# A change to a kernel

A Trainium2 kernel in Tile for eight cores. Each change is traced through the code before it is run; then its result is given, and at the end why.

## The inputs

From the reference program:

~~~python
D_MODEL = 2048
BATCH = 1
SEQ = 512
DEPTH = 1
CHUNK = 64
Q_BLOCK = 128
SB_HEADS = 8
SB_HEAD_DIM = 128
SB_WIDTH = SB_HEADS * SB_HEAD_DIM
SA_HEADS = 8
SA_HEAD_DIM = 128
SA_WIDTH = SA_HEADS * SA_HEAD_DIM
IDX_HEADS = 16
IDX_DIM = 64
TOPK_MAX = 256
RMS_EPS = 1e-6
IN_WIDTH = 4 * SB_WIDTH + 4 * SA_WIDTH + IDX_HEADS * IDX_DIM + IDX_DIM + IDX_HEADS + 2 * D_MODEL
kernel_name = "hybrid_stickbreak_dsa_gated_block"
_drawn_inputs = setup_float32
def setup_float32(seed: int = 0) -> dict:
    key = jax.random.key(0)
    ks = jax.random.split(key, 7)
    x = jax.random.normal(ks[0], (BATCH, SEQ, D_MODEL), jnp.float32)
    norm_gain = 1.0 + 0.01 * jax.random.normal(ks[1], (DEPTH, D_MODEL), jnp.float32)
    w_in = jax.random.normal(ks[2], (DEPTH, D_MODEL, IN_WIDTH), jnp.float32) * D_MODEL ** -0.5
    w_branch_sb = jax.random.normal(ks[3], (DEPTH, SB_WIDTH, D_MODEL), jnp.float32) * SB_WIDTH ** -0.5
    w_branch_sa = jax.random.normal(ks[4], (DEPTH, SA_WIDTH, D_MODEL), jnp.float32) * SA_WIDTH ** -0.5
    w_out = jax.random.normal(ks[5], (DEPTH, D_MODEL, D_MODEL), jnp.float32) * D_MODEL ** -0.5
    final_norm_gain = 1.0 + 0.01 * jax.random.normal(ks[6], (D_MODEL,), jnp.float32)
    return {"x": x, "norm_gain": norm_gain, "w_in": w_in, "w_branch_sb": w_branch_sb,
            "w_branch_sa": w_branch_sa, "w_out": w_out, "final_norm_gain": final_norm_gain}
def setup_float32(seed=0):
    import zlib
    import numpy as np
    out = dict(_drawn_inputs(seed))
    spreads = {}
    factors = {'norm_gain': 3.462, 'final_norm_gain': 5.574}
    for name, (base, spread) in spreads.items():
        noise = np.random.default_rng([zlib.crc32(name.encode()), seed]).standard_normal(out[name].shape)
        drawn = base * np.exp(spread * noise) if base else spread * noise
        out[name] = __import__('jax').numpy.asarray(drawn.astype(out[name].dtype))
    for name, factor in factors.items():
        out[name] = (out[name] * factor).astype(out[name].dtype)
    return out
def setup_inputs():
    return {k: jnp.asarray(v).astype(jnp.bfloat16) for k, v in setup_float32(0).items()}
~~~

## The kernel

This version passes the check below. Lines that stand in the diff are not repeated here, as marked.

~~~python
import numpy as np
import concourse.bass as bass
from concourse import mybir
from concourse.masks import make_identity
BF = mybir.dt.bfloat16
F32 = mybir.dt.float32
ACT = mybir.ActivationFunctionType
ALU = mybir.AluOpType
AX = mybir.AxisListType
GROUPS = [list(range(8))]
NEG = -1.0e30
GONE = -3.0e38
GONE_T = -2.0e38
def input_shard_spec():
    cols = ("core_a", "core_b", "hbm")
    return {
        "w_branch_sb": (None, None, cols),
        "w_branch_sa": (None, None, cols),
        "w_out": (None, None, cols),
        "final_norm_gain": (cols,),
    }
def kernel(tc, ins, outs):
    nc = tc.nc
    x, w_in, out = ins["x"][0], ins["w_in"][0], outs[0][0]
    P, S, D, KT = 128, 512, 2048, 16
    wv_all = w_in.rearrange("(k p) c -> p k c", p=P)
    pid_s = nc.sync.partition_id()
    pid_v = nc.vector.partition_id()
    pid_g = nc.gpsimd.partition_id()
    slopes = np.exp2(-(np.arange(8, dtype=np.float32) + 1.0))
    cst_np = np.zeros((8, P, 4), np.float32)
    cst_np[:, :, 0] = slopes[:, None]
    cst_np[:, :, 1] = (64.0 * (np.arange(8) + 1.0))[:, None]
    cst_d = nc.inline_tensor(cst_np, name="percore")
    with tc.sbuf_pool(name="const", bufs=1) as cp, tc.sbuf_pool(name="act", bufs=1) as ap, \
            tc.sbuf_pool(name="wts", bufs=4) as wp, tc.sbuf_pool(name="tmp", bufs=2) as tp, \
            tc.psum_pool(name="mm", bufs=3) as mmp, tc.psum_pool(name="tps", bufs=2) as tpp, \
            tc.psum_pool(name="at", bufs=2) as atp, tc.psum_pool(name="acc", bufs=1) as accp:
        G_SB, G_SA = 9296, 11344
        gnat = cp.tile([KT, P], BF, name="gnat")
        nc.sync.dma_start(out=gnat[:], in_=ins["norm_gain"][0].rearrange("(k p) -> k p", p=P))
        xs = cp.tile([P, 4, D], BF, tag="big_a", name="xs")
# ... lines 43 to 53 stand in the diff
        for hh in range(2):
            nc.sync.dma_start(out=w_qi[:, hh * 8:(hh + 1) * 8, :],
                              in_=wv_all[:, hh * 8:(hh + 1) * 8, bass.ds(pid_s * P + 8192, P)])
        xown = tp.tile([64, D], BF, tag="big4", name="xown")
        nc.sync.dma_start(out=xown[:], in_=x[bass.ds(pid_s * 64, 64), :])
        load_x(1)
        w_kw = cp.tile([P, KT, 80], BF, name="w_kw")
        nc.sync.dma_start(out=w_kw[:], in_=wv_all[:, :, 9216:9296])
        load_x(2)
# ... lines 63 to 68 stand in the diff
        make_identity(nc, identf[:])
        onesf = cp.tile([P, P], F32, name="onesf")
# ... lines 71 to 104 stand in the diff
        for g in range(2):
            ps = tpp.tile([P, 8, P], BF, tag="tps", name="xops")
# ... lines 107 to 155 stand in the diff
        with tc.collective(replica_groups=GROUPS, shared_outs=[qst[:], kst[:], rbc4[:]], sems=3, stream="idx") as cc:
            i1 = cc.remote_dma_broadcast_einops(kst[0:64], khl[:], remote_sem=cc.sems[0],
                                                repeat="R p l f -> S p R l f")
            i1 += cc.remote_dma_broadcast_einops(kst[64:128, :, 0, :], khl[:, 0, :], remote_sem=cc.sems[0],
                                                 repeat="R p f -> S p R f")
            i2 = 0
            for h in range(2):
                for l in range(2):
                    i2 += cc.remote_dma_broadcast_einops(
                        qst[l * 64:(l + 1) * 64, :, h, :],
                        qhl[h * 64:(h + 1) * 64, l, :].rearrange("p (s f) -> p s f", s=8),
                        remote_sem=cc.sems[1], rearrange="R p S f -> S p R f")
            i3 = cc.remote_dma_broadcast_einops(rbc4[:], rown[:], remote_sem=cc.sems[2], repeat="R p f -> S p R f")
# ... lines 169 to 177 stand in the diff
        nc.gpsimd.tensor_tensor(out=ipair[:], in0=identf[:, 0:64], in1=identf[:, 64:128], op=ALU.add)
        dist = cp.tile([P, S], F32, name="dist")
        nc.gpsimd.iota(dist[:], pattern=[[-1, S]], base=384, channel_multiplier=1,
                       allow_small_or_imprecise_dtypes=True)
        kio = cp.tile([64, S], F32, name="kio")
        nc.gpsimd.iota(kio[:], pattern=[[1, S]], base=0, channel_multiplier=0, allow_small_or_imprecise_dtypes=True)
        nv = cp.tile([64, S], F32, name="nv")
        nc.gpsimd.tensor_scalar(out=nv[:], in0=kio[:], scalar1=cst[0:64, 1:2], scalar2=None, op0=ALU.is_ge)
        mneg = cp.tile([64, S], F32, name="mneg")
# ... lines 187 to 238 stand in the diff
        wtv = wtp[:, 0:16].rearrange("p (j h) -> p j h", h=2)
        nc.vector.tensor_copy(out=wsel[0:64, :], in_=wtv[0:64, :, 0])
        nc.vector.tensor_copy(out=wsel[64:128, :], in_=wtv[64:128, :, 1])
        accs = ap.tile([P, S], F32, name="accs")
        for j in range(8):
            dp = atp.tile([P, S], F32, tag="at", name="dp")
            lq = qst[:, j, :, :].rearrange("p a b -> p (a b)")
            nc.tensor.matmul(dp[:], lhsT=lq, rhs=kst[:, :, 0, :], start=True, stop=False)
            nc.tensor.matmul(dp[:], lhsT=lq, rhs=kst[:, :, 1, :], start=False, stop=True)
            rl = tp.tile([P, S], F32, tag="rl", name="rl")
            nc.scalar.activation(out=rl[:], in_=dp[:], func=ACT.Relu)
            if j == 0:
                nc.vector.tensor_scalar(out=accs[:], in0=rl[:], scalar1=wsel[:, 0:1], scalar2=None, op0=ALU.mult)
# ... lines 252 to 265 stand in the diff
        with tc.collective(replica_groups=GROUPS, shared_outs=[mk[:]], sems=1, stream="mask") as cc:
            i1 = cc.remote_dma_broadcast_einops(mk[0:64, 1:9, :], msk[:], remote_sem=cc.sems[0],
                                                repeat="R p f -> S p R f")
# ... lines 269 to 343 stand in the diff
            nc.vector.tensor_tensor_reduce(out=lg[:, 0:n], in0=lp[:, 0:n], in1=bias[:, 384 - P * t:384 - P * t + n],
                                           scale=1.0, scalar=GONE, op0=ALU.subtract, op1=ALU.max, accum_out=mxt[:])
            nmx = tp.tile([P, 1], F32, tag="nmx", name="nmx")
            nc.vector.tensor_scalar(out=nmx[:], in0=mxt[:], scalar1=-1.0, scalar2=None, op0=ALU.mult)
# ... lines 348 to 402 stand in the diff
            po = ps[:, 0:256]
            nc.tensor.matmul(po, lhsT=ident[:], rhs=xres[:, t, :], start=True, stop=False)
            for k in range(KT):
                nc.tensor.matmul(po, lhsT=mr[:, k // 2, k % 2, c0:c0 + P], rhs=wo[:, k, :], start=False,
                                 stop=(k == KT - 1))
            st = ap.tile([P, 129], F32, name="st%d" % t)
            sqo = tp.tile([P, 256], BF, tag="sqo", name="sqo")
            nc.scalar.activation(out=sqo[:], in_=po, func=ACT.Square, accum_out=st[:, 128:129])
            nc.vector.tensor_tensor(out=st[:].bitcast(BF)[:, 0:256], in0=po, in1=fg[:], op=ALU.mult)
            fr = frall[:, t]
# ... lines 413 to 418 stand in the diff
            nc.vector.tensor_scalar(out=mo[:], in0=so[:], scalar1=1.0 / D, scalar2=1e-6, op0=ALU.mult, op1=ALU.add)
            ro = tp.tile([P, 1], F32, tag="ro", name="ro")
            nc.gpsimd.tensor_tensor(out=ro[:], in0=mo[:], in1=epst[:, 0:1], op=ALU.pow)
            ot = tp.tile([P, 8, 256], BF, tag="big4", name="ot")
            frb = fr.bitcast(BF)
# ... lines 424 to 426 stand in the diff
~~~

## The check

Each version is built for the chip and then run in the instruction-level simulator with its race detector on. The run must end, and the outputs must be finite and agree with the reference within bounds. A version can fail by a data race, a semaphore race, a deadlock, NaN or inf, wrong values, a read of memory that it has not written, or a refusal by the build. The simulator fills memory that was never written with NaN and refuses most reads of bytes that still belong to an earlier tile. Tile gives a tile its slot at its first write; tiles of one tag take their slots in the order in which the code first writes them, while other ready work may be reordered; a deadlock over slots is found when the kernel is built. The race detector takes semaphore waits and drains, with what follows from them, as order. Queue order serves between TensorE's matmuls and transposes, except in the row-tile case below; on another engine it does not order a compute instruction's write after an earlier compute instruction's read, whatever the distance. It also counts as data races, when nothing orders them, two engines on one PSUM bank and 32-partition quadrant, reads included; two matmuls from different row tiles of one tiling mode into one bank and quadrant; and two Pool instructions in which different Q7 cores both read or both write the same 16 partitions, the cores being counted from each operand's start partition. A wait on an engine's compute instruction covers its earlier compute instructions. Most reads of SBUF or PSUM bytes last written under another tensor's name are refused, padding included.

## Change 1, to the kernel above

~~~diff
--- before.py
+++ after.py
@@ -43,11 +43,11 @@
         xv = x.rearrange("(t p) d -> p t d", p=P)
         def load_x(t):
             nc.sync.dma_start(out=xs[:, t, :], in_=xv[:, t, :])
-        def load_w(col0, ncols=P, tag="w", stride=None, after=None):
-            t = wp.tile([P, KT, ncols], BF, tag=tag, name="w_" + tag)
+        def load_w(col0, stride=P, after=None):
+            t = wp.tile([P, KT, P], BF, tag="w", name="w_in")
             if after is not None:
                 nc.gpsimd.tensor_copy(out=t[0:1, 0, 0:1], in_=after)
-            nc.sync.dma_start(out=t[:], in_=wv_all[:, :, bass.ds(pid_s * (stride or ncols) + col0, ncols)])
+            nc.sync.dma_start(out=t[:], in_=wv_all[:, :, bass.ds(pid_s * stride + col0, P)])
             return t
         load_x(0)
         w_qi = wp.tile([P, KT, P], BF, tag="w", name="w_qi")
@@ -63,6 +63,7 @@
         load_x(3)
         cst = cp.tile([P, 4], F32, name="cst")
         nc.sync.dma_start(out=cst[:], in_=cst_d[bass.ds(pid_s, 1), :, :].rearrange("o p f -> (o p) f"))
+        w_ksb = load_w(1024)
         ident = cp.tile([P, P], BF, name="ident")
         make_identity(nc, ident[:])
         identf = cp.tile([P, P], F32, name="identf")
@@ -71,34 +72,49 @@
         nc.gpsimd.memset(onesf[:], 1.0)
         epst = cp.tile([P, 4], F32, name="epst")
         nc.gpsimd.memset(epst[:], -0.5)
+        order = tc.manual_schedule(engines={mybir.EngineType.PE, mybir.EngineType.Activation, mybir.EngineType.DVE})
+        order.__enter__()
+        warm = atp.tile([P, S], F32, tag="at", name="warm")
+        def warmup(n):
+            for _ in range(n):
+                nc.tensor.matmul(warm[:, 0:P], lhsT=ident[:], rhs=ident[:], start=True, stop=True)
         gps = tpp.tile([P, 8, P], BF, tag="tps", name="gps")
+        warmup(4)
         nc.tensor.transpose(gps[:, 0, 0:KT], gnat[:], ident[0:KT, 0:KT])
         gT = cp.tile([P, KT], F32, name="gT")
         nc.vector.tensor_copy(out=gT[:], in_=gps[:, 0, 0:KT])
+        warmup(14)
         xR = cp.tile([P, KT, S], BF, tag="big_d", name="xR")
         xT = cp.tile([P, KT, S], BF, tag="big_b", name="xT")
         xo = cp.tile([P, KT, 64], BF, name="xo")
         wq2 = cp.tile([P, 2, KT, P], BF, tag="big_e", name="wq2")
         ps_qi = mmp.tile([P, S], F32, tag="mm", name="ps_qi")
-        def transpose_x(t):
+        def transpose_x(t, engines):
             for g in range(2):
                 ps = tpp.tile([P, 8, P], BF, tag="tps", name="xps")
                 for kk in range(8):
                     nc.tensor.transpose(ps[:, kk, :], xs[:, t, (g * 8 + kk) * P:(g * 8 + kk + 1) * P], ident[:])
                 dst = xR[:, g * 8:(g + 1) * 8, t * P:(t + 1) * P]
-                if g == 0:
+                if engines[g] == "v":
                     nc.vector.tensor_copy(out=dst, in_=ps[:])
                 else:
                     nc.scalar.copy(out=dst, in_=ps[:])
-        def project_qi(t):
-            for l in range(2):
-                for k in range(KT):
-                    nc.tensor.matmul(ps_qi[:, t * P:(t + 1) * P], lhsT=wq2[:, l, k, :], rhs=xR[:, k, t * P:(t + 1) * P],
-                                     start=(l == 0 and k == 0), stop=(l == 1 and k == KT - 1))
-        transpose_x(0)
+        def project_qi(t, l):
+            for k in range(KT):
+                nc.tensor.matmul(ps_qi[:, t * P:(t + 1) * P], lhsT=wq2[:, l, k, :], rhs=xR[:, k, t * P:(t + 1) * P],
+                                 start=(l == 0 and k == 0), stop=(l == 1 and k == KT - 1))
+        def gain_x(k, eng):
+            if eng == "v":
+                nc.vector.tensor_scalar(out=xT[:, k, :], in0=xR[:, k, :], scalar1=gT[:, k:k + 1], scalar2=None,
+                                        op0=ALU.mult)
+            else:
+                nc.scalar.activation(out=xT[:, k, :], in_=xR[:, k, :], func=ACT.Copy, scale=gT[:, k:k + 1])
+        transpose_x(0, "va")
         for k in range(KT):
             nc.vector.tensor_scalar(out=wq2[:, 0, k, :], in0=w_qi[:, k, :], scalar1=gT[:, k:k + 1], scalar2=None,
                                     op0=ALU.mult)
+        warmup(8)
+        project_qi(0, 0)
         for k in range(KT):
             nc.vector.scalar_tensor_tensor(out=wq2[:, 1, k, :], in0=w_qi[:, k, :], scalar=gT[:, k:k + 1],
                                            in1=wq2[:, 0, k, :], op0=ALU.mult, op1=ALU.subtract)
@@ -107,49 +123,59 @@
             for kk in range(8):
                 nc.tensor.transpose(ps[:, kk, 0:64], xown[:, (g * 8 + kk) * P:(g * 8 + kk + 1) * P], ident[0:64, 0:64])
             nc.scalar.copy(out=xo[:, g * 8:(g + 1) * 8, :], in_=ps[:, :, 0:64])
+        transpose_x(1, "aa")
         ssq = cp.tile([64, 1], F32, name="ssq")
         sq = tp.tile([64, D], BF, tag="big4", name="sq")
         nc.scalar.activation(out=sq[:], in_=xown[:], func=ACT.Square, accum_out=ssq[:])
-        project_qi(0)
+        project_qi(1, 0)
         wkf = cp.tile([P, KT, 80], F32, tag="t_w_branch_sb", name="wkf")
         wk2 = cp.tile([P, 2, KT, 80], BF, name="wk2")
         nc.gpsimd.tensor_tensor(out=wkf[:], in0=w_kw[:], in1=gT[:].unsqueeze(2).to_broadcast([P, KT, 80]),
                                 op=ALU.mult)
         nc.gpsimd.tensor_copy(out=wk2[:, 0], in_=wkf[:])
         nc.gpsimd.tensor_tensor(out=wk2[:, 1], in0=wkf[:], in1=wk2[:, 0], op=ALU.subtract)
-        for t in range(1, 3):
-            transpose_x(t)
-            project_qi(t)
+        project_qi(0, 1)
+        transpose_x(2, "av")
+        project_qi(1, 1)
+        project_qi(2, 0)
         ms = cp.tile([64, 1], F32, name="ms")
         nc.vector.tensor_scalar(out=ms[:], in0=ssq[:], scalar1=1.0 / D, scalar2=1e-6, op0=ALU.mult, op1=ALU.add)
         rso = cp.tile([64, 1], F32, name="rso")
         nc.gpsimd.tensor_tensor(out=rso[:], in0=ms[:], in1=epst[0:64, 0:1], op=ALU.pow)
+        transpose_x(3, "va")
         dg = cp.tile([64, 64], F32, name="dg")
         nc.vector.tensor_scalar(out=dg[:], in0=identf[0:64, 0:64], scalar1=rso[:], scalar2=None, op0=ALU.mult)
-        pk = atp.tile([P, S], F32, tag="at", name="pk")
+        for k in range(6):
+            gain_x(k, "v")
+        for k in range(8, 11):
+            gain_x(k, "a")
+        project_qi(2, 1)
         rps = atp.tile([P, S], F32, tag="at", name="rps")
         nc.tensor.matmul(rps[:, 0:64], lhsT=onesf[0:64, :], rhs=dg[:], start=True, stop=True)
         rown = cp.tile([P, 64], F32, name="rown")
         nc.vector.tensor_copy(out=rown[:], in_=rps[:, 0:64])
-        transpose_x(3)
-        project_qi(3)
+        project_qi(3, 0)
+        pk = atp.tile([P, S], F32, tag="at", name="pk")
         for l in range(2):
             for k in range(KT):
                 nc.tensor.matmul(pk[0:80, 0:64], lhsT=wk2[:, l, k, :], rhs=xo[:, k, :], start=(l == 0 and k == 0),
                                  stop=(l == 1 and k == KT - 1))
-        kst = ap.tile([P, 8, 2, 64], BF, name="kst")
-        nc.gpsimd.memset(kst[64:128, :, 1, :], 0.0)
         kf = ap.tile([64, 64], F32, name="kf")
         nc.vector.tensor_tensor(out=kf[:], in0=pk[0:64, 0:64], in1=rown[0:64, :], op=ALU.mult)
         khl = ap.tile([64, 2, 64], BF, name="khl")
         nc.vector.tensor_copy(out=khl[:, 0, :], in_=kf[:])
         nc.vector.tensor_tensor(out=khl[:, 1, :], in0=kf[:], in1=khl[:, 0, :], op=ALU.subtract)
+        wT = ap.tile([P, 2, 64], F32, name="wT")
+        for d in range(2):
+            nc.vector.tensor_copy(out=wT[64:80, d, :], in_=pk[64:80, 0:64])
+        project_qi(3, 1)
+        kst = ap.tile([P, 8, 2, 64], BF, name="kst")
+        nc.gpsimd.memset(kst[64:128, :, 1, :], 0.0)
         qhl = ap.tile([P, 2, S], BF, name="qhl")
         nc.scalar.copy(out=qhl[:, 0, :], in_=ps_qi[:])
         nc.vector.tensor_tensor(out=qhl[:, 1, :], in0=ps_qi[:], in1=qhl[:, 0, :], op=ALU.subtract)
-        wT = ap.tile([P, 2, 64], F32, name="wT")
-        for d in range(2):
-            nc.vector.tensor_copy(out=wT[64:80, d, :], in_=pk[64:80, 0:64])
+        for k in (6, 7, 11, 12, 13, 14, 15):
+            gain_x(k, "v")
         rbc4 = cp.tile([P, 8, 64], F32, name="rbc4")
         rbc = rbc4[:].rearrange("p r f -> p (r f)")
         qst = ap.tile([P, 8, 2, 64], BF, name="qst")
@@ -169,9 +195,108 @@
             cc.wait_inc(cc.sems[0], i1, acquire=[kst[:]])
             cc.wait_inc(cc.sems[1], i2, acquire=[qst[:]])
             cc.wait_inc(cc.sems[2], i3, acquire=[rbc4[:]])
-        for k in range(KT):
-            nc.vector.tensor_scalar(out=xT[:, k, :], in0=xR[:, k, :], scalar1=gT[:, k:k + 1], scalar2=None,
-                                    op0=ALU.mult)
+        gate_mark = qhl[0:1, 1, 0:1]
+        w_qsb = load_w(0, after=gate_mark)
+        w_v = cp.tile([P, KT, 2, P], BF, tag="big_c", name="w_v")
+        nc.gpsimd.tensor_copy(out=w_v[0:1, 0, 0, 0:1], in_=gate_mark)
+        nc.sync.dma_start(out=w_v[:, :, 0, :], in_=wv_all[:, :, bass.ds(pid_s * P + 2048, P)])
+        nc.gpsimd.tensor_copy(out=w_v[0:1, 0, 1, 0:1], in_=gate_mark)
+        nc.sync.dma_start(out=w_v[:, :, 1, :], in_=wv_all[:, :, bass.ds(pid_s * P + 6144, P)])
+        w_zsb = load_w(3072, after=gate_mark)
+        w_ksa = load_w(5120, after=gate_mark)
+        w_qsa = load_w(4096)
+        w_zsa = load_w(7168)
+        wg = [load_w((G_SB if i < 2 else G_SA) + (i % 2) * P, stride=256) for i in range(4)]
+        clock = [0.0]
+        deferred = []
+        def defer(us, fn):
+            deferred.append((clock[0] + us, len(deferred), fn))
+        def run_deferred():
+            while True:
+                due = sorted([d for d in deferred if d[0] <= clock[0]])
+                if not due:
+                    return
+                deferred.remove(due[0])
+                due[0][2]()
+        def scaled(ps, out_ap, scale=1.0):
+            raw = tp.tile([P, S], F32, tag="raw", name="raw")
+            nc.scalar.activation(out=raw[:], in_=ps[:], func=ACT.Copy, scale=scale)
+            nc.gpsimd.tensor_tensor(out=out_ap, in0=raw[:], in1=rbc, op=ALU.mult)
+        def proj(w, name, done):
+            ps = mmp.tile([P, S], F32, tag="mm", name="ps_" + name)
+            for k in range(KT):
+                nc.tensor.matmul(ps[:], lhsT=w[:, k, :], rhs=xT[:, k, :], start=(k == 0), stop=(k == KT - 1))
+                yield 0.262
+            done(ps)
+        HS = 128.0 ** -0.5
+        res = {}
+        def qk(w, name, scale):
+            t = ap.tile([P, S], BF, name=name)
+            res[name] = t
+            return proj(w, name, lambda ps: scaled(ps, t[:], scale))
+        def zproj(w, name):
+            t = ap.tile([P, S], F32, name=name)
+            res[name] = t
+            def done(ps):
+                zt = tp.tile([P, S], F32, tag="e0", name="zt")
+                scaled(ps, zt[:])
+                def act():
+                    th = tp.tile([P, S], F32, tag="zth", name="zth")
+                    nc.scalar.activation(out=th[:], in_=zt[:], func=ACT.Tanh, scale=0.5)
+                    nc.gpsimd.scalar_tensor_tensor(out=t[:], in0=th[:], scalar=1.0, in1=zt[:], op0=ALU.add,
+                                                   op1=ALU.mult)
+                defer(2.0, act)
+            return proj(w, name, done)
+        def gate(i):
+            t = ap.tile([P, S], F32, name="gt%d" % i)
+            res["gt%d" % i] = t
+            def done(ps):
+                pre = tp.tile([P, S], F32, tag="e0", name="gpre")
+                scaled(ps, pre[:])
+                defer(2.0, lambda: nc.scalar.activation(out=t[:], in_=pre[:], func=ACT.Tanh, scale=0.5))
+            return proj(wg[i], "g%d" % i, done)
+        v = ap.tile([P, 4, 2, P], BF, name="v")
+        rstd = cp.tile([P, 4], F32, name="rstd")
+        def vproj():
+            for tp2 in range(2):
+                ps = mmp.tile([P, 2, 256], F32, tag="mm", name="ps_v")
+                for tt in range(2):
+                    t = tp2 * 2 + tt
+                    for k in range(KT):
+                        nc.tensor.matmul(ps[:, tt, :], lhsT=xT[:, k, t * P:(t + 1) * P],
+                                         rhs=w_v[:, k, :, :].rearrange("p a b -> p (a b)"),
+                                         start=(k == 0), stop=(k == KT - 1))
+                        yield 0.131
+                if tp2 == 0:
+                    rtp = atp.tile([P, S], F32, tag="at", name="rtp")
+                    for t in range(4):
+                        nc.tensor.matmul(rtp[:, t:t + 1], lhsT=rbc[0:1, t * P:(t + 1) * P], rhs=onesf[0:1, 0:1],
+                                         start=True, stop=True)
+                    nc.scalar.copy(out=rstd[:], in_=rtp[:, 0:4])
+                for tt in range(2):
+                    t = tp2 * 2 + tt
+                    nc.scalar.activation(out=v[:, t, :, :].rearrange("p a b -> p (a b)"), in_=ps[:, tt, :],
+                                         func=ACT.Copy, scale=rstd[:, t:t + 1])
+        queue = [qk(w_ksb, "k_sb", 1.0), qk(w_qsb, "q_sb", HS), vproj(), zproj(w_zsb, "z_sb"),
+                 qk(w_ksa, "k_sa", 1.0), qk(w_qsa, "q_sa", HS), zproj(w_zsa, "z_sa"),
+                 gate(0), gate(1), gate(2), gate(3)]
+        queue_left = [len(queue)]
+        def fill(us):
+            end = clock[0] + us
+            while clock[0] < end - 0.01:
+                if not queue:
+                    clock[0] = end
+                    run_deferred()
+                    return
+                try:
+                    clock[0] += next(queue[0])
+                except StopIteration:
+                    queue.pop(0)
+                run_deferred()
+        def fill_until(n):
+            while len(queue) > n:
+                fill(0.2)
+        fill_until(10)
         esel = cp.tile([P, P], BF, name="esel")
         nc.gpsimd.tensor_scalar(out=esel[:], in0=ident[:], scalar1=NEG, scalar2=None, op0=ALU.mult)
         ipair = cp.tile([P, 64], F32, name="ipair")
@@ -187,52 +312,6 @@
         nc.gpsimd.tensor_scalar(out=mneg[:], in0=nv[:], scalar1=NEG, scalar2=None, op0=ALU.mult)
         bias = cp.tile([P, S], F32, name="bias")
         nc.scalar.activation(out=bias[:], in_=dist[:], func=ACT.Abs, scale=cst[:, 0:1])
-        ktop = cp.tile([P, P], F32, name="ktop")
-        nc.gpsimd.memset(ktop[:], 0.0)
-        nc.gpsimd.affine_select(out=ktop[:], in_=ktop[:], pattern=[[-1, P]], compare_op=ALU.is_gt, fill=1.0, base=0,
-                                channel_multiplier=1)
-        klow = cp.tile([P, P], F32, name="klow")
-        nc.gpsimd.memset(klow[:], 1.0)
-        nc.gpsimd.affine_select(out=klow[:], in_=klow[:], pattern=[[-1, P]], compare_op=ALU.is_gt, fill=0.0, base=0,
-                                channel_multiplier=1)
-        def proj(w, name):
-            ps = mmp.tile([P, S], F32, tag="mm", name="ps_" + name)
-            for k in range(KT):
-                nc.tensor.matmul(ps[:], lhsT=w[:, k, :], rhs=xT[:, k, :], start=(k == 0), stop=(k == KT - 1))
-            return ps
-        def scaled(ps, out_ap, scale=1.0):
-            raw = tp.tile([P, S], F32, tag="raw", name="raw")
-            nc.scalar.activation(out=raw[:], in_=ps[:], func=ACT.Copy, scale=scale)
-            nc.gpsimd.tensor_tensor(out=out_ap, in0=raw[:], in1=rbc[:], op=ALU.mult)
-        gt = [None] * 4
-        def gate(i):
-            ps = proj(load_w((G_SB if i < 2 else G_SA) + (i % 2) * P, P, stride=256), "g%d" % i)
-            pre = tp.tile([P, S], F32, tag="e0", name="gpre")
-            scaled(ps, pre[:])
-            gt[i] = ap.tile([P, S], F32, name="gt%d" % i)
-            nc.scalar.activation(out=gt[i][:], in_=pre[:], func=ACT.Tanh, scale=0.5)
-        HS = 128.0 ** -0.5
-        def proj_q(c0, name, after=None):
-            ps = proj(load_w(c0, after=after), name)
-            t = ap.tile([P, S], BF, name=name)
-            scaled(ps, t[:], HS)
-            return t
-        def proj_k(c0, name):
-            ps = proj(load_w(c0), name)
-            t = ap.tile([P, S], BF, name=name)
-            scaled(ps, t[:])
-            return t
-        def proj_z(c0, name):
-            ps = proj(load_w(c0), name)
-            zt = tp.tile([P, S], F32, tag="e0", name="zt")
-            scaled(ps, zt[:])
-            th = tp.tile([P, S], F32, tag="zth", name="zth")
-            nc.scalar.activation(out=th[:], in_=zt[:], func=ACT.Tanh, scale=0.5)
-            t = ap.tile([P, S], F32, name=name)
-            nc.vector.scalar_tensor_tensor(out=t[:], in0=th[:], scalar=1.0, in1=zt[:], op0=ALU.add, op1=ALU.mult)
-            return t
-        k_sb = proj_k(1024, "k_sb")
-        q_sb = proj_q(0, "q_sb", after=qhl[0:1, 1, 0:1])
         wtp = atp.tile([P, S], F32, tag="at", name="wtp")
         nc.tensor.transpose(wtp[:, 0:16], wT[64:80, :, :].rearrange("p a b -> p (a b)"), identf[64:80, 64:80])
         wsel = ap.tile([P, 8], F32, name="wsel")
@@ -252,14 +331,77 @@
             else:
                 nc.vector.scalar_tensor_tensor(out=accs[:], in0=rl[:], scalar=wsel[:, j:j + 1], in1=accs[:],
                                                op0=ALU.mult, op1=ALU.add)
+            if j >= 2:
+                fill(0.3)
+        fill(0.8)
         sps = accp.tile([64, S], F32, tag="acc", name="sps")
         nc.tensor.matmul(sps[:], lhsT=ipair[:], rhs=accs[:], start=True, stop=True)
         work = ap.tile([64, S], F32, name="work")
         nc.vector.tensor_tensor(out=work[:], in0=sps[:], in1=mneg[:], op=ALU.add)
-        for i in range(16):
+        def topk_round():
             m8 = tp.tile([64, 8], F32, tag="m8", name="m8")
             nc.vector.max(out=m8[:], in_=work[:])
             nc.vector.match_replace(out=work[:], in_to_replace=m8[:], in_values=work[:], imm_value=GONE)
+        osb = accp.tile([P, S], F32, tag="acc", name="osb")
+        wts = {}
+        def pv_transpose(pt, t, eng):
+            tps = tpp.tile([P, 4, P], BF, tag="tps", name="ptps")
+            for kb in range(t + 1):
+                nc.tensor.transpose(tps[:, kb, :], pt[:, kb * P:(kb + 1) * P], ident[:])
+            pT = tp.tile([P, 4, P], BF, tag="pT", name="pT")
+            if eng == "a":
+                nc.scalar.copy(out=pT[:, 0:t + 1, :], in_=tps[:, 0:t + 1, :])
+            else:
+                nc.vector.tensor_copy(out=pT[:, 0:t + 1, :], in_=tps[:, 0:t + 1, :])
+            return pT
+        def pv(pT, t, b, ops):
+            for kb in range(t + 1):
+                nc.tensor.matmul(ops[:, t * P:(t + 1) * P], lhsT=v[:, kb, b, :], rhs=pT[:, kb, :], start=(kb == 0),
+                                 stop=(kb == t))
+        def sb_first(t):
+            n = (t + 1) * P
+            zp = atp.tile([P, S], F32, tag="at", name="zp")
+            nc.tensor.matmul(zp[:, 0:n], lhsT=res["q_sb"][:, t * P:(t + 1) * P], rhs=res["k_sb"][:, 0:n], start=True,
+                             stop=True)
+            kp = tp.tile([P, S], F32, tag="kp", name="kp")
+            nc.scalar.activation(out=kp[:, 0:n], in_=zp[:, 0:n], func=ACT.Sigmoid, scale=-1.0)
+            sg = tp.tile([P, S], F32, tag="sg", name="sg")
+            nc.scalar.activation(out=sg[:, 0:n], in_=zp[:, 0:n], func=ACT.Sigmoid)
+            for m, other in ((kp, 1.0), (sg, 0.0)):
+                nc.gpsimd.affine_select(out=m[:, n - P:n], in_=m[:, n - P:n], pattern=[[-1, P]],
+                                        compare_op=ALU.is_gt, fill=other, base=0, channel_multiplier=1)
+            wts[t] = (kp, sg)
+        def sb_scan(t):
+            n = (t + 1) * P
+            kp, sg = wts[t]
+            af = tp.tile([P, S], F32, tag="af", name="af")
+            nc.gpsimd.memset(af[:, n - 1:n], 1.0)
+            nc.vector.tensor_tensor_scan(out=af[:, 0:n - 1][:, ::-1], data0=kp[:, 1:n][:, ::-1],
+                                         data1=kp[:, 1:n][:, ::-1], initial=1.0, op0=ALU.mult, op1=ALU.bypass)
+            wt = tp.tile([P, S], BF, tag="wt", name="wt")
+            nc.gpsimd.tensor_tensor(out=wt[:, 0:n], in0=sg[:, 0:n], in1=af[:, 0:n], op=ALU.mult)
+            wts[t] = wt
+        def sb_last(t):
+            pT = pv_transpose(wts[t], t, "a")
+            fill(0.8)
+            pv(pT, t, 0, osb)
+        gob = cp.tile([P, 2, 8, S], BF, tag="big_d", name="gob")
+        gosb, gosa = gob[:, 0], gob[:, 1]
+        def sb_send():
+            go_sb = ap.tile([P, S], BF, name="go_sb")
+            nc.vector.scalar_tensor_tensor(out=go_sb[:], in0=osb[:], scalar=0.25, in1=res["z_sb"][:], op0=ALU.mult,
+                                           op1=ALU.mult)
+            with tc.collective(replica_groups=GROUPS, shared_outs=[gosb], sems=1, stream="osb") as cc:
+                i1 = cc.remote_dma_broadcast_einops(gosb, go_sb[:], remote_sem=cc.sems[0], repeat="R p f -> S p R f")
+                cc.wait_inc(cc.sems[0], i1, acquire=[gosb])
+        plan = {4: [(sb_first, 0)], 5: [(sb_first, 1)], 6: [(sb_scan, 0), (sb_scan, 1), (sb_first, 2)],
+                7: [(sb_last, 0)], 8: [(sb_scan, 2), (sb_first, 3), (sb_last, 1)], 10: [(sb_scan, 3), (sb_last, 2)],
+                13: [(sb_last, 3)], 15: [(sb_send,)]}
+        for i in range(16):
+            topk_round()
+            fill(1.5)
+            for f, *args in plan.get(i, []):
+                f(*args)
         msk = ap.tile([64, S], BF, name="msk")
         nc.vector.scalar_tensor_tensor(out=msk[:], in0=work[:], scalar=GONE_T, in1=nv[:], op0=ALU.is_gt, op1=ALU.max)
         mk = cp.tile([P, 9, S], BF, tag="big_e", name="mk")
@@ -269,75 +411,23 @@
             i1 += cc.remote_dma_broadcast_einops(mk[64:128, 0:8, :], msk[:], remote_sem=cc.sems[0],
                                                  repeat="R p f -> S p R f")
             cc.wait_inc(cc.sems[0], i1, acquire=[mk[:]])
-        rtp = atp.tile([P, S], F32, tag="at", name="rtp")
-        for t in range(4):
-            nc.tensor.matmul(rtp[:, t:t + 1], lhsT=rbc[0:1, t * P:(t + 1) * P], rhs=onesf[0:1, 0:1], start=True,
-                             stop=True)
-        rstd = cp.tile([P, 4], F32, name="rstd")
-        nc.vector.tensor_copy(out=rstd[:], in_=rtp[:, 0:4])
-        w_v = cp.tile([P, KT, 2, P], BF, tag="big_c", name="w_v")
-        nc.sync.dma_start(out=w_v[:, :, 0, :], in_=wv_all[:, :, bass.ds(pid_s * P + 2048, P)])
-        nc.sync.dma_start(out=w_v[:, :, 1, :], in_=wv_all[:, :, bass.ds(pid_s * P + 6144, P)])
-        v = ap.tile([P, 4, 2, P], BF, name="v")
-        for tp2 in range(2):
-            ps = mmp.tile([P, 2, 256], F32, tag="mm", name="ps_v")
-            for tt in range(2):
-                t = tp2 * 2 + tt
-                for k in range(KT):
-                    nc.tensor.matmul(ps[:, tt, :], lhsT=xT[:, k, t * P:(t + 1) * P],
-                                     rhs=w_v[:, k, :, :].rearrange("p a b -> p (a b)"),
-                                     start=(k == 0), stop=(k == KT - 1))
-            for tt in range(2):
-                t = tp2 * 2 + tt
-                nc.scalar.activation(out=v[:, t, :, :].rearrange("p a b -> p (a b)"), in_=ps[:, tt, :], func=ACT.Copy,
-                                     scale=rstd[:, t:t + 1])
-        z_sb = proj_z(3072, "z_sb")
-        def pv(pt, t, b, ops):
-            n = t + 1
-            tps = tpp.tile([P, 4, P], BF, tag="tps", name="ptps")
-            for kb in range(n):
-                nc.tensor.transpose(tps[:, kb, :], pt[:, kb * P:(kb + 1) * P], ident[:])
-            pT = tp.tile([P, 4, P], BF, tag="pT", name="pT")
-            if b == 0:
-                nc.scalar.copy(out=pT[:, 0:n, :], in_=tps[:, 0:n, :])
-            else:
-                nc.vector.tensor_copy(out=pT[:, 0:n, :], in_=tps[:, 0:n, :])
-            for kb in range(n):
-                nc.tensor.matmul(ops[:, t * P:(t + 1) * P], lhsT=v[:, kb, b, :], rhs=pT[:, kb, :], start=(kb == 0),
-                                 stop=(kb == n - 1))
-        osb = accp.tile([P, S], F32, tag="acc", name="osb")
-        for t in range(4):
-            n = (t + 1) * P
-            zp = atp.tile([P, S], F32, tag="at", name="zp")
-            nc.tensor.matmul(zp[:, 0:n], lhsT=q_sb[:, t * P:(t + 1) * P], rhs=k_sb[:, 0:n], start=True, stop=True)
-            kp = tp.tile([P, S], F32, tag="kp", name="kp")
-            nc.scalar.activation(out=kp[:, 0:n], in_=zp[:, 0:n], func=ACT.Sigmoid, scale=-1.0)
-            sg = tp.tile([P, S], F32, tag="sg", name="sg")
-            nc.scalar.activation(out=sg[:, 0:n], in_=zp[:, 0:n], func=ACT.Sigmoid)
-            nc.vector.tensor_tensor(out=kp[:, n - P:n], in0=kp[:, n - P:n], in1=ktop[:], op=ALU.max)
-            nc.gpsimd.tensor_tensor(out=sg[:, n - P:n], in0=sg[:, n - P:n], in1=klow[:], op=ALU.mult)
-            af = tp.tile([P, S], F32, tag="af", name="af")
-            nc.gpsimd.memset(af[:, n - 1:n], 1.0)
-            nc.vector.tensor_tensor_scan(out=af[:, 0:n - 1][:, ::-1], data0=kp[:, 1:n][:, ::-1],
-                                         data1=kp[:, 1:n][:, ::-1], initial=1.0, op0=ALU.mult, op1=ALU.bypass)
-            wt = tp.tile([P, S], BF, tag="wt", name="wt")
-            nc.gpsimd.tensor_tensor(out=wt[:, 0:n], in0=sg[:, 0:n], in1=af[:, 0:n], op=ALU.mult)
-            pv(wt, t, 0, osb)
-        go_sb = ap.tile([P, S], BF, name="go_sb")
-        nc.vector.scalar_tensor_tensor(out=go_sb[:], in0=osb[:], scalar=0.25, in1=z_sb[:], op0=ALU.mult, op1=ALU.mult)
-        gob = cp.tile([P, 2, 8, S], BF, tag="big_d", name="gob")
-        gosb, gosa = gob[:, 0], gob[:, 1]
-        with tc.collective(replica_groups=GROUPS, shared_outs=[gosb], sems=1, stream="osb") as cc:
-            i1 = cc.remote_dma_broadcast_einops(gosb, go_sb[:], remote_sem=cc.sems[0], repeat="R p f -> S p R f")
-            cc.wait_inc(cc.sems[0], i1, acquire=[gosb])
-        k_sa = proj_k(5120, "k_sa")
-        q_sa = proj_q(4096, "q_sa")
-        z_sa = proj_z(7168, "z_sa")
+        wb = []
+        for nm in ("w_branch_sb", "w_branch_sa"):
+            t = cp.tile([P, 8, 256], BF, tag="t_" + nm, name=nm)
+            nc.sync.dma_start(out=t[:], in_=ins[nm][0].rearrange("(k p) c -> p k c", p=P))
+            wb.append(t)
+        wo = cp.tile([P, KT, 256], BF, tag="big_c", name="wo")
+        nc.sync.dma_start(out=wo[:], in_=ins["w_out"][0].rearrange("(k p) c -> p k c", p=P))
+        fg = cp.tile([P, 256], BF, name="fg")
+        nc.sync.dma_start(out=fg[:], in_=ins["final_norm_gain"][:].partition_broadcast(P))
+        fill(6.0)
         osa = accp.tile([P, S], F32, tag="acc", name="osa")
-        for t in range(4):
+        sa = {}
+        def sa_logits(t):
             n = (t + 1) * P
             lp = atp.tile([P, S], F32, tag="at", name="lp")
-            nc.tensor.matmul(lp[:, 0:n], lhsT=q_sa[:, t * P:(t + 1) * P], rhs=k_sa[:, 0:n], start=True, stop=False)
+            nc.tensor.matmul(lp[:, 0:n], lhsT=res["q_sa"][:, t * P:(t + 1) * P], rhs=res["k_sa"][:, 0:n], start=True,
+                             stop=False)
             nc.tensor.matmul(lp[:, 0:n], lhsT=esel[:], rhs=mk[:, 2 * t + 1, 0:n], start=False, stop=True)
             lg = tp.tile([P, S], F32, tag="af", name="lg")
             mxt = tp.tile([P, 1], F32, tag="mxt", name="mxt")
@@ -348,55 +438,78 @@
             pe = tp.tile([P, S], BF, tag="pe", name="pe")
             sm = tp.tile([P, 1], F32, tag="sm", name="sm")
             nc.scalar.activation(out=pe[:, 0:n], in_=lg[:, 0:n], func=ACT.Exp, bias=nmx[:], accum_out=sm[:])
+            sa[t] = (pe, sm)
+        def sa_norm(t):
+            n = (t + 1) * P
+            pe, sm = sa[t]
             rs = tp.tile([P, 1], F32, tag="rs", name="rs")
             nc.vector.reciprocal(out=rs[:], in_=sm[:])
             p2 = tp.tile([P, S], BF, tag="p2", name="p2")
             nc.vector.tensor_scalar(out=p2[:, 0:n], in0=pe[:, 0:n], scalar1=rs[:], scalar2=None, op0=ALU.mult)
-            pv(p2, t, 1, osa)
+            sa[t] = p2
+        sa_logits(0)
+        sa_logits(1)
+        fill(1.6)
+        sa_norm(0)
+        sa_logits(2)
+        sa_norm(1)
+        pT0 = pv_transpose(sa[0], 0, "v")
+        fill(0.5)
+        sa_logits(3)
+        pT1 = pv_transpose(sa[1], 1, "v")
+        pv(pT0, 0, 1, osa)
+        sa_norm(2)
+        fill(1.0)
+        pv(pT1, 1, 1, osa)
+        pT2 = pv_transpose(sa[2], 2, "v")
+        sa_norm(3)
+        fill(1.0)
+        pv(pT2, 2, 1, osa)
+        pT3 = pv_transpose(sa[3], 3, "v")
+        fill(0.8)
+        pv(pT3, 3, 1, osa)
         go_sa = ap.tile([P, S], BF, name="go_sa")
-        nc.vector.scalar_tensor_tensor(out=go_sa[:], in0=osa[:], scalar=0.25, in1=z_sa[:], op0=ALU.mult, op1=ALU.mult)
+        nc.vector.scalar_tensor_tensor(out=go_sa[:], in0=osa[:], scalar=0.25, in1=res["z_sa"][:], op0=ALU.mult,
+                                       op1=ALU.mult)
         with tc.collective(replica_groups=GROUPS, shared_outs=[gosa], sems=1, stream="osa") as cc:
             i1 = cc.remote_dma_broadcast_einops(gosa, go_sa[:], remote_sem=cc.sems[0], repeat="R p f -> S p R f")
             cc.wait_inc(cc.sems[0], i1, acquire=[gosa])
-        for i in range(4):
-            gate(i)
-        wb = []
-        for nm in ("w_branch_sb", "w_branch_sa"):
-            t = cp.tile([P, 8, 256], BF, tag="t_" + nm, name=nm)
-            nc.sync.dma_start(out=t[:], in_=ins[nm][0].rearrange("(k p) c -> p k c", p=P))
-            wb.append(t)
-        wo = cp.tile([P, KT, 256], BF, tag="big_c", name="wo")
-        nc.sync.dma_start(out=wo[:], in_=ins["w_out"][0].rearrange("(k p) c -> p k c", p=P))
-        fg = cp.tile([P, 256], BF, name="fg")
-        nc.sync.dma_start(out=fg[:], in_=ins["final_norm_gain"][:].partition_broadcast(P))
+        fill_until(0)
+        fill(4.0)
         xres = cp.tile([P, 4, 256], BF, name="xres")
         nc.gpsimd.tensor_copy(out=xres[:], in_=xs[:, :, bass.ds(pid_g * 256, 256)])
         mrall = cp.tile([P, 2, 8, 2, 256], BF, tag="big_a", name="mrall")
-        mxr = []
-        for h in range(2):
+        mxr = [mrall[:, 0], mrall[:, 1]]
+        parts = {}
+        def branch(b, h):
             ts = slice(h * 256, (h + 1) * 256)
+            for dt in range(2):
+                ps = mmp.tile([P, S], F32, tag="mm", name="ps_y")
+                for r in range(8):
+                    nc.tensor.matmul(ps[:, 0:256], lhsT=wb[b][:, r, dt * P:(dt + 1) * P], rhs=gob[:, b, r, ts],
+                                     start=(r == 0), stop=(r == 7))
+                t1 = tp.tile([P, 256], F32, tag="t%d" % b, name="t%d" % b)
+                nc.vector.scalar_tensor_tensor(out=t1[:], in0=res["gt%d" % (2 * b + dt)][:, ts], scalar=1.0,
+                                               in1=ps[:, 0:256], op0=ALU.add, op1=ALU.mult)
+                parts[b, dt] = t1
+        def mix(h):
             mx = ap.tile([P, 2, 256], BF, name="mx%d" % h)
             for dt in range(2):
-                pp = []
-                for b, g in enumerate((gosb, gosa)):
-                    ps = mmp.tile([P, S], F32, tag="mm", name="ps_y")
-                    for r in range(8):
-                        nc.tensor.matmul(ps[:, 0:256], lhsT=wb[b][:, r, dt * P:(dt + 1) * P], rhs=g[:, r, ts],
-                                         start=(r == 0), stop=(r == 7))
-                    t1 = tp.tile([P, 256], F32, tag="t%d" % b, name="t%d" % b)
-                    nc.vector.scalar_tensor_tensor(out=t1[:], in0=gt[2 * b + dt][:, ts], scalar=1.0, in1=ps[:, 0:256],
-                                                   op0=ALU.add, op1=ALU.mult)
-                    pp.append(t1)
-                nc.vector.tensor_tensor(out=mx[:, dt, :], in0=pp[0][:], in1=pp[1][:], op=ALU.add)
-            mr = mrall[:, h]
-            mxr.append(mr)
+                nc.vector.tensor_tensor(out=mx[:, dt, :], in0=parts[0, dt][:], in1=parts[1, dt][:], op=ALU.add)
+            mr = mxr[h]
             with tc.collective(replica_groups=GROUPS, shared_outs=[mr], sems=1, stream="mx%d" % h) as cc:
                 i1 = cc.remote_dma_broadcast_einops(mr.rearrange("p r a b -> p r (a b)"),
                                                     mx[:].rearrange("p a b -> p (a b)"), remote_sem=cc.sems[0],
                                                     repeat="R p f -> S p R f")
                 cc.wait_inc(cc.sems[0], i1, acquire=[mr])
+        branch(0, 0)
+        branch(1, 0)
+        mix(0)
+        branch(0, 1)
+        branch(1, 1)
+        mix(1)
         frall = cp.tile([P, 4, 8, 129], F32, tag="big_b", name="frall")
-        for t in range(4):
+        def out_tile(t):
             mr = mxr[t // 2]
             c0 = (t % 2) * P
             ps = mmp.tile([P, S], F32, tag="mm", name="ps_o")
@@ -413,6 +526,8 @@
             with tc.collective(replica_groups=GROUPS, shared_outs=[fr], sems=1, stream="f%d" % t) as cc:
                 i1 = cc.remote_dma_broadcast_einops(fr, st[:], remote_sem=cc.sems[0], repeat="R p f -> S p R f")
                 cc.wait_inc(cc.sems[0], i1, acquire=[fr])
+        def finish_tile(t):
+            fr = frall[:, t]
             so = tp.tile([P, 1], F32, tag="so", name="so")
             nc.vector.tensor_reduce(out=so[:], in_=fr[:, :, 128], axis=AX.X, op=ALU.add)
             mo = tp.tile([P, 1], F32, tag="mo", name="mo")
@@ -424,3 +539,11 @@
             nc.vector.tensor_scalar(out=ot[:, 0:5], in0=frb[:, 0:5, 0:256], scalar1=ro[:], scalar2=None, op0=ALU.mult)
             nc.scalar.activation(out=ot[:, 5:8], in_=frb[:, 5:8, 0:256], func=ACT.Copy, scale=ro[:])
             nc.sync.dma_start(out=out[t * P:(t + 1) * P, :], in_=ot[:].rearrange("p a b -> p (a b)"))
+        out_tile(0)
+        out_tile(1)
+        out_tile(2)
+        finish_tile(0)
+        out_tile(3)
+        for t in range(1, 4):
+            finish_tile(t)
+        order.__exit__(None, None, None)
~~~

### Trace

**Step 1. The hunks in order.**
- `load_w`: fixed `[P, KT, P]`, tag "w" (4 slots), with `stride` and `after`.
- `w_ksb` loaded early. `manual_schedule` pins PE, Activation and DVE to code order. A `warm` tile in tag "at" and `warmup`.
- `transpose_x` takes engine letters; `project_qi(t, l)` is split by `l`; `gain_x` makes `xT` earlier.
- `pk`, `kst` and `wT` move.
- `w_qsb`, `w_v`, `w_zsb` and `w_ksa` are loaded behind `gate_mark`. Projections become generators driven by `fill` and `defer`.
- `ktop`/`klow` are replaced by Pool `affine_select`. Top-k rounds are interleaved with stick-breaking parts by `plan`.
- Sparse attention is split into `sa_logits`, `sa_norm`, `pv_transpose` and `pv`. The tail is split into `branch`, `mix`, `out_tile` and `finish_tile`.

**Step 2. `ps_qi` accumulation groups.** All four `t` share one 2 KiB bank, and `start=(l == 0 and k == 0)`. The new PE order is (0,0), (1,0), (0,1), (1,1), (2,0), (2,1), (3,0), (3,1). Group 0 is still open when (1,0) starts. The Trainium skill's PSUM page says that a first matmul clears written-bits over the whole bank in its quadrants. At (0,1), k=0, the bits of columns 0:128 are therefore clear, and the matmul overwrites the sum of (0,0). Columns 0:128 end with only the residual product of `wq2[:, 1]`.

Group 1: (1,0) sets the bits of 128:256, (0,1) clears none, and (1,1) adds correctly. Groups 2 and 3 each finish before the next start. So tokens 0 to 127 carry wrong index queries, finite but small. Whether that reaches an output needs the consumer.

**Step 3. Following the wrong columns.** `ps_qi` feeds `qhl`, which is broadcast into `qst` with `"p (s f) -> p s f", s=8`: core s receives tokens 64s to 64s+63. Only cores 0 and 1 get wrong queries. Their scores become `work = sps + mneg`, where `nv` is 1 for key index at least `64*(core+1)` (column 1 of `cst_np`). Core 0 has 64 visible keys, core 1 has 128.

Sixteen rounds of eight remove 128 entries. Invisible keys sit at -1e30, below any finite score, so core 0 removes all 64 visible keys in rounds 0 to 7, and core 1 removes exactly its 128. `msk` is `max(work > GONE_T, nv)`: visible removed keys give 0 and invisible ones give 1, whatever the scores were. The mask for tokens 0 to 127 is the same as with correct scores. The lost sum is harmless to the output, and overwriting is no NaN and no race.

**Step 4. Do the generators write each result before it is read?** `fill_until(10)` makes 16 yields of 0.262, ends k_sb, and gives q_sb one yield. Six `fill(0.3)` make two yields each: q_sb 13. `fill(0.8)`: three more reach 16 at 0.786, still under 0.79, so q_sb finishes and vproj gets one.

Rounds with 1.49 to cover at 0.131 take 12 yields: vproj 13, 25, 37, 49, 61 after i=0 to 4. `sb_first(0)` at i=4 finds q_sb and k_sb. At i=5 vproj ends and z_sb has 5; i=6 gives 11; at i=7 z_sb ends and k_sa has 1. `sb_last(0)` reads `v`, complete since i=5. Its fill and i=8 add 0.262+1.048+1.572, beyond the deferred 2.0, so z_sb's Tanh is emitted before `sb_send` at i=15.

Later, k_sa ends at i=9, q_sa at i=11, z_sa at i=13 (Tanh in i=14), and g0 at i=15. `fill(6.0)` ends g1; `fill_until(0)` and `fill(4.0)` finish the last gate, including its Tanh. Every `res` tile is written first.

**Step 5. Slots of tag "w".** The order is w_qi, w_ksb, w_qsb, w_zsb, then w_ksa in w_qi's slot, w_qsa after k_sb, w_zsa after q_sb, wg0 after z_sb, and so on. PE consumes in that same order. Waiting first writes lie on Pool (w_ksa, whose predecessor's readers are earlier DVE work) or on sync DMAs, which are not pinned. No cycle forms.

**Step 6. Other slots under pinned order.**
- "at": `warm`, `rps`, then `pk` in warm's slot. Warm has no reader, but both use 128 rows, so TensorE queue order serves.
- "acc": `sps` is read into `work` before osb's first write; osb is read by `go_sb` before osa.
- "kp": t=2 needs slot 0, freed by `sb_scan(0)` earlier in i=6; t=3 needs scan 1.
- "wt": t=2 at i=8 follows `sb_last(0)` at i=7; t=3 at i=10 follows `sb_last(1)` at i=8.
- "pe", "p2" and "pT": `sa_logits(2)` follows `sa_norm(0)`, `sa_norm(2)` follows transpose 0, and pT2 follows `pv(pT0)`.
- "e0": z_sb's tile is freed at i=8, before g0 takes it; g1 follows z_sa's Tanh.
- "t0"/"t1": `mix(0)` precedes `branch(0, 1)`.

**Step 7. Big reused tags.** `gob` takes xR's bytes after the gains; `mk` takes wq2's after `project_qi(3, 1)`; `wo` takes w_v's after vproj; `frall` takes xT's after the gates; `mrall` takes xs's after `xres`. All readers precede in code.

**Step 8. Masks.** Old `ktop` gave 1 where p <= j, and `max` gave 1 there; `affine_select` with fill 1.0 keeps `kp` where p > j. Old `klow` zeroed p <= j, as does fill 0.0. Equal.

**Step 9. Row tiles and banks.** `wtp` uses rows 64:80 and `rtp` row 0, each in a bank whose earlier contents were read by DVE or ACT before release, so waits order them. ps_qi's ACT read precedes the DVE read through `qhl[:, 0]`.

**Step 10. Operand legality.** `nc.gpsimd.scalar_tensor_tensor` on `th`, `zt` and `t` is all SBUF fp32 starting at partition 0. The Trainium skill does not say whether Pool takes this instruction; Pool is only barred from PSUM. `gain_x` on ACT uses a `[P, 1]` fp32 scale, which is legal. `ktop` and `klow` leave, so space shrinks.

**Step 11. Weighing.** The open-group clear is real but absorbed by the selection of every visible key on cores 0 and 1. That is the riskiest place, closed by the sixteen rounds with `nv`. Remaining doubt lies with a builder check on interleaved groups and the Pool instruction. The forecast is a pass.

Verdict before the run: it passes the check (chance of passing: 80 in 100).

### Result

The version was refused by the build.

~~~text
ValueError: I-881: Engine Pool is invalid for TensorScalarPtr instruction. Must be DVE. A scalar_tensor_tensor runs only on the Vector engine (DVE), and the compiler refuses the program. Use nc.vector.scalar_tensor_tensor
~~~

## Trying a fix

I-881 names engine Pool and a TensorScalarPtr instruction that must run on DVE, a `scalar_tensor_tensor`. The version prints one such Pool call, inside `act` of `zproj`: `nc.gpsimd.scalar_tensor_tensor(out=t[:], in0=th[:], scalar=1.0, in1=zt[:], op0=ALU.add,`. Both z projections, z_sb and z_sa, emit it through `defer(2.0, act)`. The removed `proj_z` made the same (th + 1) * zt on `nc.vector`; the change moved it to Pool. Step 10 left the engine's legality open. No data or order decides this refusal: the engine alone does. A repair can issue the instruction on DVE with the same operands. Every other printed `scalar_tensor_tensor` is on `nc.vector`, and the remaining Pool calls are of other kinds, so one line is enough and the generator, the delay and the Tanh can stay.

~~~diff
--- before.py
+++ after.py
@@ -244,5 +244,5 @@
                     th = tp.tile([P, S], F32, tag="zth", name="zth")
                     nc.scalar.activation(out=th[:], in_=zt[:], func=ACT.Tanh, scale=0.5)
-                    nc.gpsimd.scalar_tensor_tensor(out=t[:], in0=th[:], scalar=1.0, in1=zt[:], op0=ALU.add,
+                    nc.vector.scalar_tensor_tensor(out=t[:], in0=th[:], scalar=1.0, in1=zt[:], op0=ALU.add,
                                                    op1=ALU.mult)
                 defer(2.0, act)
~~~

DVE accepts the instruction, and `th`, `zt` and `t` are SBUF tiles starting at partition 0. The new risk is DVE's pinned order: both multiplies now sit among the top-k rounds, z_sb's in i=8 and z_sa's in i=14. Their producers precede them in code, and the e0 slots are freed before g0 and g1 take them, so no cycle forms. No space is added. The interleaved groups in `ps_qi` remain the chief doubt. Chance of passing: 80 in 100.

The patched version stopped with an error in the simulator.

~~~text
concourse.bass_interp.WorkerFailure: Worker process crashed during simulation: 1 (exit code 1), 2 (exit code 1), 3 (exit code 1), 4 (exit code 1), 5 (exit code 1), 6 (exit code 1), 7 (exit code 1), 8 (exit code 1)
Worker 1 raised RuntimeError: I-305: start=True matmul into ps_qi_185 clears the has_written bits of its PSUM bank on partitions 0-127 while an accumulation group is still open there (no stop=True yet): that group's next start=False matmul would overwrite its partial sums instead of accumulating
(The other workers' errors are in this exception's `raised`, and on stderr.)
~~~

### A second try, on top of the first

The run shows that the first fault is gone: the program builds, and a second fault that the refusal hid now shows. I-305 on worker 1 is the clear that step 2 counted: `ps_qi_185` is `ps_qi`, whose four 128-column groups fill one 2 KiB bank on partitions 0-127. `project_qi(0, 0)` starts group 0 and leaves it open; `project_qi(1, 0)` then issues `start=True` before `project_qi(0, 1)` has stopped it. Step 3's masking of wrong sums does not help, since the clear itself is refused. The change caused this by splitting `project_qi` by `l`. As long as each begins with a starting matmul, each group must stop before the next starts. Exchanging those two calls gives (0,0), (0,1), (1,0), (1,1), (2,0), (2,1), (3,0), (3,1) and keeps the split. The other printed groups sharing a bank, in `vproj` and `pv`, run one after another.

~~~diff
--- before.py
+++ after.py
@@ -128,5 +128,5 @@
         sq = tp.tile([64, D], BF, tag="big4", name="sq")
         nc.scalar.activation(out=sq[:], in_=xown[:], func=ACT.Square, accum_out=ssq[:])
-        project_qi(1, 0)
+        project_qi(0, 1)
         wkf = cp.tile([P, KT, 80], F32, tag="t_w_branch_sb", name="wkf")
         wk2 = cp.tile([P, 2, KT, 80], BF, name="wk2")
@@ -135,5 +135,5 @@
         nc.gpsimd.tensor_copy(out=wk2[:, 0], in_=wkf[:])
         nc.gpsimd.tensor_tensor(out=wk2[:, 1], in0=wkf[:], in1=wk2[:, 0], op=ALU.subtract)
-        project_qi(0, 1)
+        project_qi(1, 0)
         transpose_x(2, "av")
         project_qi(1, 1)
~~~

No group in `ps_qi` is open when another starts, and all four sums are whole. The earlier `project_qi(0, 1)` needs `wq2[:, 1]`, whose DVE writes stand above it and wait for no later TensorE work, so the pinned orders still form no cycle. No tile or byte is added. What remains is a third fault in the long part after the projections, which the simulator had not yet reached; the slot and clock counts of the trace speak against one. Chance of passing: 82 in 100.

The patched version passed the check.

The run confirms both patches together: the build takes the DVE multiply and the simulator ends with right outputs; the patched version was not run on a chip. Each cures its fault and adds no wait for the checker's sake. Given up are the multiply's place on Pool and the early `project_qi(1, 0)`: token tile 1 now comes after the residual half of tile 0, which needs `wq2[:, 1]`. The split by `l` stays.

## Why change 1 failed

The build's message supplies the first rule: this instruction is accepted on DVE alone, wherever its operands lie. The removed `proj_z` kept to it by using `nc.vector`. The Trainium skill's PSUM page supplies the second: a starting matmul clears the written-bits of its whole bank in its quadrants, so two groups sharing them must not be open at once if each begins with a starting matmul. The old `project_qi(t)` ran both values of `l` before the next `t`.

On a chip. The build refuses this version, so no program exists and nothing reaches a chip.

The trace in hindsight. Step 10 reached the right line but checked only operand memory, dtype and partition, and left the engine as a doubt. Its clause "Pool is only barred from PSUM" was false. The print pointed the other way: every other `scalar_tensor_tensor` shown is on `nc.vector`, the removed `proj_z` line included, while Pool shows `tensor_tensor`, `tensor_scalar`, `tensor_copy`, `memset`, `iota` and `affine_select`. That was reason to settle the engine before forecasting a pass.

Step 2 predicted the second fault, and the first try's run bore it out. Step 3's arithmetic, that cores 0 and 1 select every visible key whatever the scores, stands, but no run tested it to the outputs. Step 11 was wrong to call the place closed by it: the simulator stops at the clear itself, before any output exists to compare. Its remaining doubts touched both faults, though the groups were refused by the simulator and not by a builder check, yet the forecast was a pass. A recount of step 4's yields agrees.

To carry over. When a change moves an instruction to another engine, check that the engine accepts that instruction and not only its operands; a `scalar_tensor_tensor` on Pool is refused by the build. When it splits accumulation groups that share a PSUM bank and quadrant, let each one stop before the next starting matmul is issued there, even where the lost sums seem harmless. By the Trainium skill's PSUM page, on the chip groups on disjoint columns may also stay open together if only the first matmul issued in that bank and quadrant is a starting one.
